# A change to a kernel

A Trainium2 kernel in raw Bass. Each change is traced through the code before it is run; then its result is given, and at the end why.

## The inputs

From the reference program:

~~~python
D_MODEL = 1024
BATCH = 1
SEQ = 256
DEPTH = 1
A_HEADS = 4
A_HEAD_DIM = 128
A_WIDTH = A_HEADS * A_HEAD_DIM
A_CHUNK = 128
B_WIDTH = 512
B_KERNEL = 31
C_HEADS = 8
C_NOPE = 64
C_ROPE = 32
C_QK_DIM = C_NOPE + C_ROPE
C_VDIM = 64
C_Q_RANK = 384
C_KV_RANK = 256
Q_BLOCK = 128
ROPE_THETA = 10000.0
N_BRANCHES = 3
N_EXPERTS = 16
EXPERT_FF = 1536
CAPACITY_FACTOR = 2
EPS = 1e-6
IN_SIZES = (
    A_WIDTH,
    A_WIDTH,
    A_WIDTH,
    A_WIDTH,
    4 * A_HEADS,
    2 * B_WIDTH,
    C_Q_RANK,
    C_KV_RANK,
    C_ROPE,
    N_BRANCHES * D_MODEL,
)
IN_WIDTH = int(sum(IN_SIZES))
IN_OFFSETS = tuple(int(o) for o in np.cumsum(IN_SIZES)[:-1])
GDN_HEADS = 4
GDN_DK = 128
GDN_DV = 128
HG_HEADS = 4
HG_DK = 128
HG_DV = 128
GDN_QK = GDN_HEADS * GDN_DK
GDN_V = GDN_HEADS * GDN_DV
HG_K = HG_HEADS * HG_DK
HG_V = HG_HEADS * HG_DV
D_MIX = GDN_V + HG_V
D_IN = 2 * GDN_QK + 2 * GDN_V + 2 * GDN_HEADS + 2 * HG_K + 2 * HG_V
CONV_K = 4
CHUNK = 64
N_EXPERTS_2 = 64
TOP_K = 8
def setup_inputs(seed=0):
    out = dict(first_inputs(seed))
    for name, value in second_inputs(seed + 1).items():
        if name != "x":
            out[name + "_2"] = value
    return out
def setup_inputs(seed=0):
    import zlib
    import numpy as np
    out = dict(_drawn_inputs(seed))
    spreads = {}
    factors = {'conv_ln_b': 8.355,
     'cq_norm_g': 6.627,
     'ckv_norm_g': 3.955,
     'q_norm_g': 7.836,
     'k_norm_g': 4.671,
     'norm1_w_2': 3.488,
     'gdn_norm_w_2': 23.901,
     'hg_lb_2': 4.297,
     'hg_norm_w_2': 21.193,
     'final_norm_w_2': 8.706,
     'a_norm_g': 7.57,
     'conv_b': 5.151,
     'conv_ln_g': 8.0,
     'ffn_norm_g': 5.501,
     'norm2_w_2': 7.29,
     'router_bias_2': 5.324}
    for name, (base, spread) in spreads.items():
        noise = np.random.default_rng([zlib.crc32(name.encode()), seed]).standard_normal(out[name].shape)
        drawn = base * np.exp(spread * noise) if base else spread * noise
        out[name] = __import__('jax').numpy.asarray(drawn.astype(out[name].dtype))
    for name, factor in factors.items():
        out[name] = (out[name] * factor).astype(out[name].dtype)
    return out
~~~

## The kernel

This version passes the check below. Parts that the changes do not touch are left out, as marked.

~~~python
from contextlib import ExitStack
import numpy as np
import concourse.bass as bass
from concourse import mybir
from concourse.alu_op_type import AluOpType as ALU
F32 = mybir.dt.float32
F32R = mybir.dt.float32r
ACT = mybir.ActivationFunctionType
AX = mybir.AxisListType
P = 128
S = 256
TT = S // P
D = 1024
KD = D // P
# ... lines 15 to 20 stand in the diff
CQR, CKR = 384, 256
# ... lines 22 to 50 left out
N_PIECES = 43 + 24 + 18 * E1 + 21 + 3
# ... lines 52 to 64 left out
def build(nc, x_in, stream_in, experts_in, vec_in, cst_in, finw_in, out, order, e1_groups=E1 // 4):
    ctx = ExitStack()
    with ctx:
# ... lines 68 to 70 left out
        def sem(name):
            if name not in sems:
                sems[name] = ctx.enter_context(nc.semaphore(name))
            return sems[name]
# ... lines 75 to 78 left out
        ring, ring_r = zip(*(twice(f"piece{i}", PC) for i in range(SLOTS)))
        x_t = sb("x_t", TT * D).ap().rearrange("p (t d) -> p t d", t=TT)
        xn_t = sb("xn_t", TT * D).ap().rearrange("p (t d) -> p t d", t=TT)
        xnT = sb("xnT", KD * S).ap().rearrange("p (k s) -> p k s", k=KD)
# ... lines 83 to 86 left out
        WORK = 16420
        work, work_r = (v.ap() for v in twice("work", WORK))
        bank = [ctx.enter_context(nc.psum_tensor(f"bank{i}", [P, 512], F32)).ap() for i in range(8)]
# ... lines 90 to 95 left out
        ident, ones, tri = C("ident"), C("ones"), C("tri")
        def cols(base, at, *dims):
            n = int(np.prod(dims))
            v = base[:, at:at + n]
            if len(dims) == 2:
                v = v.rearrange("p (a b) -> p a b", a=dims[0])
            if len(dims) == 3:
                v = v.rearrange("p (a b c) -> p a b c", a=dims[0], b=dims[1])
            if len(dims) == 4:
                v = v.rearrange("p (a b c d) -> p a b c d", a=dims[0], b=dims[1], c=dims[2])
            return v
        def spread(v, n):
            return v.unsqueeze(2).to_broadcast([v.shape[0], v.shape[1], n])
        def repeated(v, n):
            return v.unsqueeze(1).to_broadcast([v.shape[0], n, v.shape[1]])
        modc, cact = small[:, 192:240], small[:, 240:248]
        diagonal = cols(sb("diagonal", 2 * P).ap(), 0, 2, P)
# ... lines 113 to 120 left out
        def full(name):
            return products[name][1:]
        def was_emptied(name):
            return bank_emptied[products[name][0]], turns[name]
        def emptied(name):
            return bank_emptied[products[name][0]]
        def held(name):
            return bank[products[name][0]]
        class Steps:
            def __init__(self, eng, s):
                self.eng, self.s, self.n = eng, s, 0
            def mark(self, ins):
                ins.then_inc(self.s, 1)
                self.n += 1
                return self.n
            def settle(self, n=None):
                self.eng.wait_ge(self.s, self.n if n is None else n)
            def link(self, ins):
                self.mark(ins)
                self.settle()
        landed = [sem(f"landed{i}") for i in range(SLOTS)]
        piece_used = sem("piece_used")
# ... lines 143 to 148 left out
        w0 = 0
        cT = cols(work, w0, 5, S)
        hT = cols(work, w0, 4, S)
# ... lines 152 to 155 left out
        v_ext = cols(work, w0, TT, AH, AD + 1)
# ... lines 157 to 163 stand in the diff
        qk_t = cols(work, w0, TT, 2 * CH, CQK)
# ... lines 165 to 169 left out
        qkT = cols(work, w0, 2 * CH, S)
# ... lines 171 to 175 left out
        rows = {r: work[0:64, w0 + S * i:w0 + S * (i + 1)] for i, r in enumerate((0, 1, 3, 4, 5))}
# ... lines 177 to 186 stand in the diff
        smax, ssum, den = small[:, 128:144], small[:, 144:160], small[:, 160:162]
        w0 = 0
# ... lines 189 to 212 left out
        w0 = 0
# ... lines 214 to 238 left out
        w0 = 2 * TT * D
# ... lines 240 to 287 left out
        def _(pe):
# ... lines 289 to 296 stand in the diff
                    products[name] = (products[name][0], piece_used, len(order))
            def fill(name, readers=1):
                b = len(products) % 8
                products[name] = (b, bank_full[b], None)
                if to_empty[b]:
                    pe.wait_ge(bank_emptied[b], to_empty[b])
                to_empty[b] += readers
                turns[name] = to_empty[b]
                return bank[b]
# ... lines 306 to 310 left out
            def turn(name, blocks, readers=1):
                ps = fill(name, readers)
                for i, (src, n) in enumerate(blocks):
                    m = src.shape[1]
                    last = pe.transpose(ps[0:m, i * n:(i + 1) * n], src, ident[0:n, 0:n])
                complete(last, name)
# ... lines 317 to 324 left out
            def feature_major(name, blocks=2):
                w = cols(piece(name), 0, KD, S)
                ps = fill(name)
                for b in range(blocks):
                    for k in range(KD):
# ... lines 330 to 346 stand in the diff
                    for hk in range(2):
# ... lines 348 to 350 left out
            def project(name, src):
                outs = [(t, n, fill(f"{name}{t}{n}")) for t in range(TT) for n in range(2)]
                for q in range(4):
                    w = cols(piece(f"{name}{q}"), 0, 2, 1024)
                    for t, n, ps in outs:
                        for kk in range(2):
                            k = 2 * q + kk
                            last = pe.matmul(ps, src[:, k, t * P:(t + 1) * P],
                                             w[:, kk, n * 512:(n + 1) * 512],
                                             start=(k == 0), stop=(k == KD - 1))
# ... lines 361 to 370 stand in the diff
                for kb in range(TT):
                    last = pe.matmul(ps[r:r + 64, 0:S], vc_t[:, kb, h, :], probT[h % 2][:, kb, :],
                                     start=(kb == 0), stop=(kb == TT - 1))
                if h % 2:
                    complete(last, f"o{h // 2}")
            def memory(h):
# ... lines 377 to 379 left out
                for d in range(2):
                    ps = fill(f"mem{h}{d}")
                    for t in range(TT):
                        for n, (c, kt) in enumerate(parts[d][t]):
                            last = pe.matmul(ps[:, t * (AD + 1):(t + 1) * (AD + 1)], w[:, c:c + P],
                                             v_ext[:, kt, h, :], start=(n == 0),
# ... lines 386 to 401 stand in the diff
            ps = fill("gates_a")
            for half in range(2):
                for k in range(KD):
                    last = pe.matmul(ps[0:64, half * S:(half + 1) * S],
                                     w[:, k, half * 64:half * 64 + 64], xnT[:, k, :],
                                     start=(k == 0), stop=(k == KD - 1))
# ... lines 408 to 419 stand in the diff
                turn(f"ckvT{t}", [(c_t[:, t, CQR + i * P:CQR + (i + 1) * P], P) for i in range(2)])
# ... lines 421 to 439 left out
            ps = fill("conv_sum")
# ... lines 441 to 457 stand in the diff
                for t in range(TT):
# ... lines 459 to 468 stand in the diff
            for i, r in enumerate((2, 4)):
# ... lines 470 to 473 left out
            for h in range(AH):
# ... lines 475 to 481 left out
                for t in range(TT):
                    last = pe.matmul(ps[:, t * S:(t + 1) * S], fqk[:, 2 * h + 1, t * P:(t + 1) * P],
# ... lines 484 to 505 stand in the diff
# ... lines 506 to 516 left out
            pe.wait_ge(sem("merged_ready"), 4)
# ... lines 518 to 542 left out
            def drain_banks():
# ... lines 544 to 551 stand in the diff
# ... lines 552 to 611 left out
            if e1_groups > 1:
                with pe.Fori(0, e1_groups - 1) as it:
# ... lines 614 to 620 stand in the diff
            for half in range(2):
                for k in range(KD):
                    last = pe.matmul(ps[0:32, half * S:(half + 1) * S], w[:, k, half * 32:half * 32 + 32],
                                     xnT[:, k, :], start=(k == 0), stop=(k == KD - 1))
# ... lines 625 to 632 stand in the diff
# ... lines 633 to 642 left out
                for half in range(2):
# ... lines 644 to 647 left out
# ... lines 648 to 655 stand in the diff
# ... lines 656 to 679 left out
            for i in range(4):
                ps = fill(f"l2{i}")
                for b in range(2):
# ... lines 683 to 689 stand in the diff
# ... lines 690 to 702 left out
            for n in range(1, LEVELS):
# ... lines 704 to 723 left out
                for half in range(2):
                    ps = fill(f"XU{n}{half}")
                    for i in range(4 * half, 4 * half + 4):
                        last = pe.matmul(ps[:, (i % 4) * P:(i % 4 + 1) * P], Xi[:, i, :], Ui[:, i, :],
# ... lines 728 to 734 stand in the diff
# ... lines 735 to 747 left out
# ... lines 748 to 754 stand in the diff
                    turn(f"oo{t}{half}", [(o_t[:, t, (4 * half + i) * P:(4 * half + i + 1) * P], P)
# ... lines 756 to 773 left out
# ... lines 774 to 781 stand in the diff
# ... lines 782 to 924 left out
        def _(act):
# ... lines 926 to 931 left out
            def square_sums(n, updates=0):
                for t in range(TT):
                    if updates:
                        act.wait_ge(sem("x_updated"), TT * (updates - 1) + t + 1)
                    steps.mark(act.activation(xn_t[:, t, :], x_t[:, t, :], ACT.Square,
# ... lines 937 to 942 stand in the diff
            act.activation(cact, V("c"), ACT.Sigmoid).then_inc(sem("c_sig"), 1)
            for j in range(4):
                act.wait_ge(*full(f"F{j + 1}"))
                act.activation(sig_u[:, j, :], held(f"F{j + 1}")[:, S:2 * S],
                               ACT.Sigmoid).then_inc(sem("glu_gate"), 1)
# ... lines 948 to 952 left out
            for i in range(3):
                act.wait_ge(*was_emptied(f"lat{i}"))
# ... lines 955 to 959 left out
            for h in range(AH):
# ... lines 961 to 966 stand in the diff
                    ins = act.activation(v_ext[:, t, 2 * i:2 * i + 2, 0:AD],
                                         cols(held(f"vo{i}"), t * S, 2, AD), ACT.Copy)
                ins.then_inc(emptied(f"vo{i}"), 1)
            for i in range(2):
                act.wait_ge(*full(f"vo{i + 2}"))
                act.activation(so_t[:, :, S * i:S * (i + 1)], cols(held(f"vo{i + 2}"), 0, TT, S),
                               ACT.Sigmoid).then_inc(emptied(f"vo{i + 2}"), 1)
# ... lines 974 to 977 left out
            for t in range(TT):
                for i, (a, b) in enumerate(((0, CQR), (CQR, CQR + CKR))):
                    n = steps.mark(act.activation(c_t[:, t, a:b], c_t[:, t, a:b], ACT.Copy,
# ... lines 981 to 986 stand in the diff
            for half in range(2):
                for t in range(TT):
                    act.wait_ge(*full(f"uq{t}{half}"))
                    act.activation(qk_t[:, t, 4 * half:4 * half + 4, :],
                                   cols(held(f"uq{t}{half}"), 0, 4, CQK),
                                   ACT.Copy).then_inc(emptied(f"uq{t}{half}"), 1)
# ... lines 993 to 996 left out
            for t in range(TT):
                for half in range(2):
# ... lines 999 to 1002 left out
                    act.activation(vc_t[:, t, 4 * half:4 * half + 4, :], kv[:, :, CN:CN + CV],
                                   ACT.Copy).then_inc(emptied(f"ukv{t}{half}"), 1)
            steps.settle()
            for half in range(2):
                for t in range(TT):
                    act.wait_ge(*was_emptied(f"uq{t}{half}"))
# ... lines 1009 to 1032 stand in the diff
                    act.wait_ge(*full(f"o{h // 2 - 1}"))
# ... lines 1034 to 1042 left out
            for h in range(CH):
# ... lines 1044 to 1051 left out
                act.nop().then_inc(emptied(f"sc{h}"), 1)
# ... lines 1053 to 1083 stand in the diff
            act.activation(aff, aff, ACT.Exp).then_inc(sem("affinity_exp"), 1)
            act.wait_ge(sem("x_normed"), 2)
            act.activation(xn_high, xn_t, ACT.Copy).then_inc(sem("xn_high_ready"), 1)
# ... lines 1087 to 1161 left out
            for i in range(2):
                act.wait_ge(*was_emptied(f"S{i + 1}"))
            act.nop().then_inc(sem("gates_by_act"), 1)
            act.preload_act_table_set("silu_and_others")
# ... lines 1166 to 1171 stand in the diff
                    ins = act.activation(iB[:, 4 * t + 2 * i:4 * t + 2 * i + 2, :],
                                         cols(held(f"U{i}"), t * S, 2, P), ACT.Copy)
                ins.then_inc(emptied(f"U{i}"), 1)
# ... lines 1175 to 1185 left out
            for n in range(1, 9):
                act.wait_ge(sem("level_args"), n)
                act.activation(hE, hE, ACT.Exp).then_inc(sem("level_exps"), 1)
                if n <= 6:
                    name = f"S{n + 4}"
                    act.wait_ge(*full(name))
                    act.activation(pad2[:, 2 * (n - 1):2 * n, CONV2 - 1:], cols(held(name), 0, 2, S),
# ... lines 1193 to 1198 stand in the diff
                act.activation(z_gate[:, :, S * i:S * (i + 1)], cols(held(f"U{i + 2}"), 0, TT, S),
# ... lines 1200 to 1336 left out
        def _(dve):
# ... lines 1338 to 1351 left out
            def read_turned(name, gain):
                for t in range(TT):
                    for hk in range(2):
                        dve.wait_ge(*full(f"{name}{t}{hk}"))
                        steps.link(tt(xnT[:, 4 * hk:4 * hk + 4, t * P:(t + 1) * P],
                                      cols(held(f"{name}{t}{hk}"), 0, 4, P),
# ... lines 1358 to 1373 stand in the diff
            tt(cact, cact, V("c"), ALU.mult).then_inc(sem("c_ready"), 1)
# ... lines 1375 to 1443 left out
            dve.nop().then_inc(sem("heads_roped"), 1)
# ... lines 1445 to 1448 left out
# ... lines 1449 to 1455 stand in the diff
# ... lines 1456 to 1459 left out
            for h in range(CH + 1):
# ... lines 1461 to 1466 left out
                if h:
                    g = h - 1
                    dve.wait_ge(sem("probs_summed"), g + 1)
# ... lines 1470 to 1477 stand in the diff
                for d in range(2):
# ... lines 1479 to 1503 left out
            for h in range(AH + 1):
                if h < AH:
# ... lines 1506 to 1523 left out
# ... lines 1524 to 1530 stand in the diff
# ... lines 1531 to 1538 left out
            for i in range(2):
                dve.wait_ge(*was_emptied(f"vo{i + 2}"))
# ... lines 1541 to 1547 stand in the diff
                dve.wait_ge(*full(f"memT{t}"))
                steps.link(tt(hT[:, :, t * P:(t + 1) * P], cols(held(f"memT{t}"), 0, 4, P),
# ... lines 1550 to 1572 stand in the diff
# ... lines 1573 to 1648 left out
            def read_modulated(name, weight, shift, scale):
                steps.link(stt(scol1, scale, 1.0, weight, ALU.add, ALU.mult))
                dve.nop().then_inc(sem("scales_ready"), 1)
                for t in range(TT):
# ... lines 1653 to 1657 left out
                    tt(out_, out_, spread(shift[:, 0:4], P), ALU.add).then_inc(sem("xnT_ready"), 1)
# ... lines 1659 to 1661 left out
# ... lines 1662 to 1670 stand in the diff
            ts(oml, lb, -1.0, 1.0, ALU.mult, ALU.add).then_inc(sem("oml_ready"), 1)
            dve.wait_ge(*was_emptied("rows2"))
# ... lines 1673 to 1777 left out
# ... lines 1778 to 1784 stand in the diff
# ... lines 1785 to 1823 left out
# ... lines 1824 to 1830 stand in the diff
# ... lines 1831 to 1837 left out
            for i in range(4):
# ... lines 1839 to 1845 stand in the diff
# ... lines 1846 to 2006 left out
            for t in range(TT):
                dve.wait_ge(sem("rstd_ready"), 4 + t + 1)
                stt(xn_t[:, t, :], x_t[:, t, :], rstd[:, t:t + 1], finw, ALU.mult,
# ... lines 2010 to 2015 stand in the diff
                pool.wait_ge(piece_used, it * 72 + max(first1 + 6 + 18 * (j - 2), first1 + 12 if j == 2 else 1))
# ... lines 2017 to 2030 left out
            for j in range(1, 4):
# ... lines 2032 to 2037 stand in the diff
                        pool.wait_ge(sem("U_ready"), 2)
                    else:
                        pool.wait_ge(*full(f"X{n - 1}{i}"))
# ... lines 2041 to 2045 left out
            nc.gpsimd.tensor_tensor(x_low, xn_t, x_high, ALU.subtract).then_inc(sem("x_low_ready"), 1)
        @block.sync
        def _(sp):
            sp.dma_start(x_t, x_in.rearrange("o (t p) d -> p (o t) d", p=P)).then_inc(inputs_landed, 16)
# ... lines 2050 to 2070 stand in the diff
                if g < N_GROUPS:
                    slots = GROUPS[g][1]
                    if slots[-1] // 8 >= rounds_known:
                        rounds_known = slots[-1] // 8 + 1
                        sp.wait_ge(sem("owners_known"), rounds_known)
# ... lines 2076 to 2131 left out
    ada = a["w_ada_2"][0]
# ... lines 2133 to 2211 left out
    order = []
    n_pieces = kw.pop("n_pieces")
# ... lines 2214 to 2233 left out
    order = make(nc, n_pieces=N_PIECES)
# ... lines 2235 to 2237 left out
~~~

## The check

Each version is built for the chip and then run in the instruction-level simulator with its race detector on. The run must end, and the outputs must be finite and agree with the reference within bounds. A version can fail by a data race, a semaphore race, a deadlock, NaN or inf, wrong values, a read of memory that it has not written, or a refusal by the build. The simulator fills memory that was never written with NaN and refuses most reads of bytes that still belong to an earlier tile.

## Change 1, to the kernel above

~~~diff
--- before.py
+++ after.py
@@ -15,6 +15,14 @@
 EPS = 1e-6
 PC = 2048
 SLOTS = 12
+N_MIX1, MIX1_SLOTS = 59, 9
+LATER = [(N_MIX1 - 9 + i) % 9 for i in range(5)] + [9, 10, 11] + [(N_MIX1 - 4 + i) % 9 for i in range(4)]
+def slot_of(n):
+    return n % MIX1_SLOTS if n < N_MIX1 else LATER[(n - N_MIX1) % SLOTS]
+def landings(n):
+    if n < N_MIX1:
+        return n // MIX1_SLOTS + 1
+    return sum(1 for i in range(N_MIX1) if i % MIX1_SLOTS == slot_of(n)) + (n - N_MIX1) // SLOTS + 1
 AH, AD = 4, 128
 BW, BK = 512, 31
 CH, CQK, CN, CR, CV = 8, 96, 64, 32, 64
@@ -157,7 +165,7 @@
         w0 += TT * AH * (AD + 1)
         so_t = cols(work, w0, TT, AH * AD)
         w0 += TT * AH * AD
-        gsig, gtmp = cols(work, w0, 3, 512), cols(work, w0 + 1536, 2, 512)
+        gtmp = cols(work, w0 + 1536, 2, 512)
         u_pad = cols(work, w0, 4, S + BK - 1)
         w0 += 4 * (S + BK - 1)
         sig_u = cols(work, w0, 4, S)
@@ -177,10 +185,8 @@
         rows[2] = rows[0]
         w0 += 5 * S
         assert w0 <= WORK, w0
-        at_gates = 5 * S + 8 * S + TT * (AH * (AD + 1) + AH * AD) + 5 * 512
-        gate_high = [work_r[:, a:a + PC] for a in (at_gates, at_gates + PC, 13 * S)]
-        gx_high, gx_low = (cols(work_r, at_gates + PC * (2 + i), KD, S) for i in range(2))
-        assert at_gates + 4 * PC <= WORK
+        def branch_gate(i, j):
+            return ring[MIX1_SLOTS + i].ap()[:, 512 * j:512 * (j + 1)]
         ones_row = C("ones", 0, 1).to_broadcast([P, S])
         rs_c, ss_c, hss, hrs = small[:, 4:8], small[:, 8:12], small[:, 16:24], small[:, 24:32]
         qkss, qkrs, acol, fcol = small[:, 32:64], small[:, 64:96], small[:, 96:112], small[:, 112:128]
@@ -289,8 +295,8 @@
             def piece(name):
                 n = len(order)
                 order.append(name)
-                pe.wait_ge(landed[n % SLOTS], 16 * (n // SLOTS + 1))
-                return ring[n % SLOTS].ap()
+                pe.wait_ge(landed[slot_of(n)], 16 * landings(n))
+                return ring[slot_of(n)].ap()
             def release(ins, name=None):
                 ins.then_inc(piece_used, 1)
                 if name:
@@ -330,17 +336,14 @@
                         last = pe.matmul(ps[:, b * S:(b + 1) * S], w[:, k, b * P:(b + 1) * P],
                                          xnT[:, k, :], start=(k == 0), stop=(k == KD - 1))
                 release(last, name)
-            def feature_major_by_parts(name, n, w_high):
-                piece(name)
-                pe.wait_ge(sem("gate_rest"), n)
-                wh, wl = cols(w_high, 0, KD, S), cols(ring_r[(len(order) - 1) % SLOTS].ap(), 0, KD, S)
-                ps = fill(name)
-                for b in range(2):
-                    for k in range(KD):
-                        for i, (w, x) in enumerate(((wh, gx_high), (wh, gx_low), (wl, gx_high))):
-                            last = pe.matmul(ps[:, b * S:(b + 1) * S], w[:, k, b * P:(b + 1) * P], x[:, k, :],
-                                             start=(k == 0 and i == 0), stop=(k == KD - 1 and i == 2))
-                release(last, name)
+            def half_of(name, b):
+                w = cols(piece(name) if b == 0 else ring[slot_of(order.index(name))].ap(), 0, KD, S)
+                ps = fill(name) if b == 0 else held(name)
+                for k in range(KD):
+                    last = pe.matmul(ps[:, b * S:(b + 1) * S], w[:, k, b * P:(b + 1) * P], xnT[:, k, :],
+                                     start=(k == 0), stop=(k == KD - 1))
+                if b:
+                    release(last, name)
             def turn_x(name, n):
                 pe.wait_ge(sem("x_normed"), n)
                 for t in range(TT):
@@ -361,10 +364,11 @@
                         if q == 3 and (t, n) != (1, 1):
                             complete(last, f"{name}{t}{n}")
                     release(last, f"{name}11" if q == 3 else None)
-            def attend(h):
+            def turn_probs(h):
                 pe.wait_ge(sem("probs_ready"), h + 1)
                 turn(f"pT{h}", [(prob[h % 2][:, t, kb * P:(kb + 1) * P], P)
                                 for kb in range(TT) for t in range(TT)])
+            def attend(h):
                 pe.wait_ge(sem("probsT_ready"), h + 1)
                 ps = fill(f"o{h // 2}") if h % 2 == 0 else held(f"o{h // 2}")
                 r = 64 * (h % 2)
@@ -386,16 +390,19 @@
                                              stop=(n == len(parts[d][t]) - 1))
                     complete(last, f"mem{h}{d}")
             modulated = [0]
-            def modulate(count):
-                for _ in range(count):
-                    name = f"ada{modulated[0]}"
-                    modulated[0] += 1
-                    w = cols(piece(name), 0, KD, S)
-                    ps = fill(name)
-                    for k in range(KD):
-                        last = pe.matmul(ps[:, 0:S], cact[:, k:k + 1].to_broadcast([P, P]), w[:, k, :],
-                                         start=(k == 0), stop=(k == KD - 1))
-                    release(last, name)
+            def modulate():
+                i = modulated[0]
+                modulated[0] += 1
+                n = len(order)
+                order.append(f"ada{i}")
+                pe.wait_ge(sem("modulation_summed"), i + 1)
+                name = f"mod{i // 4}"
+                ps = fill(name) if i % 4 == 0 else held(name)
+                for b in range(2):
+                    c = 2 * (i % 4) + b
+                    last = pe.matmul(ps[:, c:c + 1], ring[slot_of(n)].ap()[:, b * P:(b + 1) * P], ones[:, 0:1],
+                                     start=True, stop=True)
+                release(last, name if i % 4 == 3 else None)
             pe.wait_ge(inputs_landed, 48)
             turn_x("xT", 1)
             w = cols(piece("F0"), 0, KD, S)
@@ -408,12 +415,22 @@
             release(last, "gates_a")
             for i in range(1, 5):
                 feature_major(f"F{i}")
+                if i == 3:
+                    modulate()
             for i, n in enumerate((256, 256, 160)):
                 token_major(f"lat{i}", n)
+                if i != 1:
+                    modulate()
             for i in range(5, 9):
                 feature_major(f"F{i}")
+                if i % 2 == 0:
+                    modulate()
             for i in range(4):
                 token_major(f"vo{i}", 256)
+                if i % 2:
+                    modulate()
+            feature_major("g00")
+            modulate()
             pe.wait_ge(sem("latents_normed"), 1)
             for t in range(TT):
                 turn(f"cqT{t}", [(c_t[:, t, i * P:(i + 1) * P], P) for i in range(3)])
@@ -441,17 +458,23 @@
             for j in range(4):
                 last = pe.matmul(ps[:, 0:S], ones, uc[:, j, :], start=(j == 0), stop=(j == 3))
             complete(last, "conv_sum")
-            pe.wait_ge(sem("c_ready"), 1)
-            modulate(6)
+            feature_major("g01")
+            modulate()
+            feature_major("g02")
+            modulate()
+            half_of("g10", 0)
+            modulate()
+            modulate()
+            pe.wait_ge(sem("heads_roped"), 1)
+            for g in range(4):
+                for t in range(TT):
+                    turn(f"hT{g}{t}", [(qk_t[:, t, 4 * g + i, :], P) for i in range(4)])
+            half_of("g10", 1)
             pe.wait_ge(sem("conv_squared"), 1)
             ps = fill("conv_var")
             for j in range(4):
                 last = pe.matmul(ps[:, 0:S], ones, usq[:, j, :], start=(j == 0), stop=(j == 3))
             complete(last, "conv_var")
-            pe.wait_ge(sem("heads_roped"), 1)
-            for g in range(4):
-                for t in range(TT):
-                    turn(f"hT{g}{t}", [(qk_t[:, t, 4 * g + i, :], P) for i in range(4)])
             pe.wait_ge(sem("headsT_ready"), 8)
             for h in range(CH):
                 ps = fill(f"sc{h}")
@@ -459,10 +482,15 @@
                     last = pe.matmul(ps[:, t * S:(t + 1) * S], qkT[0:CQK, h, t * P:(t + 1) * P],
                                      qkT[0:CQK, CH + h, :], start=True, stop=True)
                 complete(last, f"sc{h}")
-                if h % 2:
-                    modulate(1)
+                if h:
+                    turn_probs(h - 1)
+                half_of(("g11", "g12", "g20", "g21")[h // 2], h % 2)
                 if h:
                     attend(h - 1)
+            turn_probs(CH - 1)
+            half_of("g22", 0)
+            for _ in range(4):
+                modulate()
             attend(CH - 1)
             pe.wait_ge(sem("gate_rows"), 1)
             ps = fill("gate_cols")
@@ -484,22 +512,17 @@
                                      fqk[:, 2 * h, :], start=True, stop=True)
                 complete(last, f"kq{h}")
                 if h:
-                    modulate(1)
+                    half_of(*(("g22", 1), ("g30", 0), ("g30", 1))[h - 1])
                     memory(h - 1)
-            modulate(1)
+            half_of("g31", 0)
             memory(AH - 1)
-            modulate(2)
+            half_of("g31", 1)
+            feature_major("g32")
             pe.wait_ge(sem("memory_normed"), 1)
             for t in range(TT):
                 turn(f"memT{t}", [(h_t[:, t, h, :], P) for h in range(AH)])
             for j in range(4):
-                for i in range(3):
-                    if j == 0:
-                        feature_major(f"g{j}{i}")
-                    else:
-                        feature_major_by_parts(f"g{j}{i}", 3 * (j - 1) + i + 1, gate_high[i])
                 if j == 0:
-                    pe.wait_ge(sem("gx_low"), 1)
                     pe.wait_ge(sem("conv_out"), 1)
                     pe.wait_ge(sem("memT_ready"), 2)
                     pe.wait_ge(sem("oT_ready"), 4)
@@ -544,8 +567,8 @@
                 for b in range(8):
                     pe.wait_ge(bank_emptied[b], to_empty[b])
             def piece_in_loop(n, it, rounds):
-                pe.wait_ge(landed[n % SLOTS], it * (16 * rounds) + 16 * (n // SLOTS + 1))
-                return ring[n % SLOTS].ap()
+                pe.wait_ge(landed[slot_of(n)], it * (16 * rounds) + 16 * landings(n))
+                return ring[slot_of(n)].ap()
             drain_banks()
             first1 = len(order)
             pe.nop().then_inc(sem("scattered"), 1)
@@ -614,7 +637,6 @@
                     group1(it, False)
             group1(e1_groups - 1, True)
             pe.wait_ge(sem("scatter_read"), 4 * e1_groups + 1)
-            modulate(2)
             turn_x("xV", 3)
             w = cols(piece("S0"), 0, KD, S)
             ps = fill("rows2")
@@ -625,8 +647,11 @@
             release(last, "rows2")
             for i in range(1, 5):
                 feature_major(f"S{i}")
+                if i % 2 == 0:
+                    modulate()
             for i in range(2):
                 token_major(f"U{i}", S)
+                modulate()
             def weighted_keys(n):
                 if n:
                     pe.wait_ge(sem("level_ready"), n)
@@ -648,8 +673,12 @@
                     complete(last, f"hl{n}{half}")
             for i in range(5, 11):
                 feature_major(f"S{i}")
+                if i == 5:
+                    modulate()
                 if i >= 6:
                     weighted_keys(i - 6)
+                for _ in range({6: 1, 7: 2}.get(i, 0)):
+                    modulate()
             for i in range(2, 6):
                 token_major(f"U{i}", S)
                 weighted_keys(i + 3)
@@ -683,7 +712,6 @@
                     last = pe.matmul(ps[:, b * S:(b + 1) * S], ones, qk_ss[:, 2 * i + b, :],
                                      start=True, stop=True)
                 complete(last, f"l2{i}")
-            modulate(3)
             pe.wait_ge(sem("qk_unit"), 1)
             for h in range(GH):
                 ps = fill(f"kk{h}")
@@ -728,7 +756,6 @@
                                          start=True, stop=True)
                     complete(last, f"XU{n}{half}")
             pe.wait_ge(sem("U_ready"), 2 * LEVELS)
-            modulate(1)
             pe.wait_ge(sem("vb_ready"), 1)
             def per_head(name, terms):
                 ps = fill(name)
@@ -748,7 +775,6 @@
             per_head("wS", lambda h: [(wT[:, h, :], S1[:, h, :])])
             pe.wait_ge(sem("vnew_ready"), 1)
             per_head("oA1", lambda h: [(qd[:, h, :], S1[:, h, :]), (attnT[:, 2 * h + 1, :], vnew[:, h, :])])
-            modulate(2)
             pe.wait_ge(sem("o_ready"), 1)
             for t in range(TT):
                 for half in range(2):
@@ -774,8 +800,8 @@
             drain_banks()
             first2 = len(order)
             def next_piece(n):
-                pe.wait_ge(landed[n % SLOTS], 16 * (n // SLOTS + 1))
-                return ring[n % SLOTS].ap()
+                pe.wait_ge(landed[slot_of(n)], 16 * landings(n))
+                return ring[slot_of(n)].ap()
             order.extend(["sha", "shb", "shd"])
             for part in range(2):
                 w = cols(next_piece(first2 + part), 0, 4, 2 * DE)
@@ -937,6 +963,13 @@
                                               accum_out=sq_sum[:, t:t + 1]))
                 steps.settle()
                 inverse_root(rstd, sq_sum, D).then_inc(sem("rstd_ready"), 1)
+            def read_modulation(q):
+                act.wait_ge(*full(f"mod{q}"))
+                act.activation(modc[:, 8 * q:8 * q + 8], held(f"mod{q}")[:, 0:8],
+                               ACT.Copy).then_inc(emptied(f"mod{q}"), 1)
+            def read_gate(i, j):
+                act.wait_ge(*full(f"g{j}{i}"))
+                act.activation(branch_gate(i, j), held(f"g{j}{i}"), ACT.Copy).then_inc(emptied(f"g{j}{i}"), 1)
             act.preload_act_table_set("natural_log_exp_and_others")
             square_sums(1)
             act.preload_act_table_set("sigmoid_and_others")
@@ -961,6 +994,8 @@
                 act.wait_ge(*full(f"F{h + 5}"))
                 act.activation(fqk[:, 2 * h:2 * h + 2, :], cols(held(f"F{h + 5}"), 0, 2, S),
                                ACT.Copy).then_inc(emptied(f"F{h + 5}"), 1)
+                if h == 1:
+                    read_modulation(0)
             for i in range(2):
                 act.wait_ge(*full(f"vo{i}"))
                 for t in range(TT):
@@ -981,6 +1016,8 @@
                                                   scale=rs_c[:, 2 * i + t:2 * i + t + 1]))
             steps.settle()
             act.nop().then_inc(sem("latents_normed"), 1)
+            read_gate(0, 0)
+            read_modulation(1)
             act.wait_ge(sem("forget_abs"), 1)
             steps.link(act.activation(rows[4], rows[4], ACT.Exp, scale=-1.0))
             act.activation(rows[4], rows[4], ACT.Ln, bias=1.0).then_inc(sem("forget_log"), 1)
@@ -1009,24 +1046,28 @@
             act.activation(qk_sq, qk_t, ACT.Square).then_inc(sem("heads_squared"), 1)
             act.wait_ge(sem("head_sums"), 1)
             inverse_root(qkrs, qkss, CQK).then_inc(sem("head_rstd"), 1)
+            read_gate(1, 0)
+            read_gate(2, 0)
+            read_modulation(2)
+            for g in range(4):
+                for t in range(TT):
+                    act.wait_ge(*full(f"hT{g}{t}"))
+                    ins = act.activation(qkT[0:CQK, 4 * g:4 * g + 4, t * P:(t + 1) * P],
+                                         cols(held(f"hT{g}{t}"), 0, 4, P)[0:CQK], ACT.Copy)
+                    ins.then_inc(emptied(f"hT{g}{t}"), 1)
+            for g in range(4):
+                for t in range(TT):
+                    act.wait_ge(*was_emptied(f"hT{g}{t}"))
+            act.nop().then_inc(sem("headsT_ready"), 8)
             act.wait_ge(sem("conv_centred"), 1)
             act.activation(usq, uc, ACT.Square).then_inc(sem("conv_squared"), 1)
+            read_gate(0, 1)
             act.wait_ge(*full("conv_var"))
             steps.link(act.activation(usq[:, 0, :], held("conv_var")[:, 0:S], ACT.Ln, scale=1.0 / BW,
                                       bias=C("eps")))
             steps.link(act.activation(usq[:, 0, :], usq[:, 0, :], ACT.Exp, scale=-0.5))
             act.nop().then_inc(emptied("conv_var"), 1)
             act.nop().then_inc(sem("conv_rstd"), 1)
-            for g in range(4):
-                for t in range(TT):
-                    act.wait_ge(*full(f"hT{g}{t}"))
-                    ins = act.activation(qkT[0:CQK, 4 * g:4 * g + 4, t * P:(t + 1) * P],
-                                         cols(held(f"hT{g}{t}"), 0, 4, P)[0:CQK], ACT.Copy)
-                    ins.then_inc(emptied(f"hT{g}{t}"), 1)
-            for g in range(4):
-                for t in range(TT):
-                    act.wait_ge(*was_emptied(f"hT{g}{t}"))
-            act.nop().then_inc(sem("headsT_ready"), 8)
             def read_attention(h):
                 act.wait_ge(*full(f"pT{h}"))
                 if h >= 2:
@@ -1053,31 +1094,31 @@
                 act.nop().then_inc(sem("probs_summed"), 1)
                 if h:
                     read_attention(h - 1)
+                if h % 2:
+                    read_gate(*((1, 1), (2, 1), (0, 2), (1, 2))[h // 2])
             read_attention(CH - 1)
+            read_modulation(3)
             act.wait_ge(sem("floor_rows"), 1)
             act.activation(rows[4], rows[4], ACT.Exp, scale=-1.0).then_inc(sem("gate_rows"), 1)
             for h in range(AH):
                 act.wait_ge(sem("weight_args"), h + 1)
                 act.activation(warg[h % 2], warg[h % 2], ACT.Exp).then_inc(sem("weight_exps"), 1)
+                if h == 2:
+                    read_gate(2, 2)
+            read_gate(0, 3)
             act.wait_ge(sem("memory_sums"), 1)
             inverse_root(hrs, hss, AD).then_inc(sem("memory_rstd"), 1)
             act.preload_act_table_set("sigmoid_and_others")
             act.wait_ge(sem("conv_affine"), 1)
             act.activation(usq, uc, ACT.Sigmoid).then_inc(sem("conv_sig"), 1)
-            act.wait_ge(*full("memT1"))
-            act.activation(gx_high, xnT, ACT.Copy).then_inc(sem("gx_high"), 1)
-            for j in range(4):
-                for i in range(3):
-                    act.wait_ge(*full(f"g{j}{i}"))
-                    if j:
-                        act.wait_ge(sem("merged_ready"), j)
-                    steps.link(act.activation(gsig[:, i, :], held(f"g{j}{i}"), ACT.Sigmoid))
-                    act.nop().then_inc(emptied(f"g{j}{i}"), 1)
-                    act.nop().then_inc(sem("branch_gate"), 1)
-                    if j < 3:
-                        n = order.index(f"g{j + 1}{i}")
-                        act.wait_ge(landed[n % SLOTS], 16 * (n // SLOTS + 1))
-                        act.activation(gate_high[i], ring[n % SLOTS].ap(), ACT.Copy).then_inc(sem("gate_high"), 1)
+            for i in range(3):
+                if i:
+                    act.wait_ge(*full(f"g3{i}"))
+                    act.activation(branch_gate(i, 3), held(f"g3{i}"), ACT.Sigmoid).then_inc(emptied(f"g3{i}"), 1)
+                for j in range(3 if i else 4):
+                    act.wait_ge(*was_emptied(f"g{j}{i}"))
+                early = ring[MIX1_SLOTS + i].ap()[:, 0:(1536 if i else PC)]
+                act.activation(early, early, ACT.Sigmoid).then_inc(sem("branch_gates"), 1)
             act.preload_act_table_set("natural_log_exp_and_others")
             square_sums(2, updates=1)
             act.wait_ge(sem("logits_shifted"), 1)
@@ -1166,6 +1207,7 @@
             for i in range(2):
                 put(f"S{i + 3}", wide(hq)[:, 512 * i:512 * (i + 1)], func=ACT.Silu)
             act.nop().then_inc(sem("gates_by_act"), 1)
+            read_modulation(4)
             for i in range(2):
                 act.wait_ge(*full(f"U{i}"))
                 for t in range(TT):
@@ -1193,6 +1235,7 @@
                                    ACT.Copy).then_inc(emptied(name), 1)
                 if n == 2:
                     put("hx", wide(ATx))
+                    read_modulation(5)
             act.preload_act_table_set("silu_and_others")
             for i in range(4):
                 act.wait_ge(*full(f"U{i + 2}"))
@@ -1358,16 +1401,6 @@
                                       spread(gain[:, 4 * hk:4 * hk + 4], P), ALU.mult))
                         dve.nop().then_inc(emptied(f"{name}{t}{hk}"), 1)
                         dve.nop().then_inc(sem("xnT_ready"), 1)
-            read_parts = [0]
-            def read_modulation(count):
-                for _ in range(count):
-                    i = read_parts[0]
-                    read_parts[0] += 1
-                    dve.wait_ge(*full(f"ada{i}"))
-                    tt(diagonal, cols(held(f"ada{i}"), 0, 2, P), repeated(ident, 2),
-                       ALU.mult).then_inc(emptied(f"ada{i}"), 1)
-                    dve.wait_ge(*was_emptied(f"ada{i}"))
-                    steps.link(dve.tensor_reduce(modc[:, 2 * i:2 * i + 2], diagonal, AX.X, ALU.add))
             scale_x(1)
             read_turned("xT", V("mix_g"))
             dve.wait_ge(sem("c_sig"), 1)
@@ -1449,7 +1482,6 @@
             steps.settle()
             dve.nop().then_inc(emptied("conv_sum"), 1)
             dve.nop().then_inc(sem("conv_centred"), 1)
-            read_modulation(6)
             dve.wait_ge(sem("conv_rstd"), 1)
             steps.link(tt(uc, uc, usq[:, 0:1, :].to_broadcast([P, 4, S]), ALU.mult))
             for j in range(4):
@@ -1470,8 +1502,6 @@
                     steps.link(dve.reciprocal(ssum[:, 2 * g:2 * g + 2], ssum[:, 2 * g:2 * g + 2]))
                     steps.link(tt(prob[g % 2], prob[g % 2], spread(ssum[:, 2 * g:2 * g + 2], S), ALU.mult))
                     dve.nop().then_inc(sem("probs_ready"), 1)
-                if h < CH and h % 2:
-                    read_modulation(1)
             dve.wait_ge(*full("gate_cols"))
             gc = held("gate_cols")[:, 0:256].rearrange("p (i t r) -> p i t r", i=2, t=TT)
             for i, o in enumerate((acol, fcol)):
@@ -1524,7 +1554,6 @@
                     dve.nop().then_inc(sem("weights_ready"), 1)
                 if h:
                     combine(h - 1)
-                    read_modulation(1)
             hv = h_t.rearrange("p t h d -> p (t h) d")
             h_sq = cols(warg[0], 0, 6, AD), cols(warg[1], 0, 2, AD)
             steps.mark(tt(h_sq[0], hv[:, 0:6, :], hv[:, 0:6, :], ALU.mult))
@@ -1541,7 +1570,6 @@
             steps.link(tt(h_t.rearrange("p t h d -> p (t h d)"), h_t.rearrange("p t h d -> p (t h d)"),
                           so_t.rearrange("p t d -> p (t d)"), ALU.mult))
             dve.nop().then_inc(sem("memory_normed"), 1)
-            read_modulation(2)
             dve.wait_ge(sem("conv_sig"), 1)
             tt(uc, uc, usq, ALU.mult).then_inc(sem("conv_out"), 1)
             for t in range(TT):
@@ -1550,23 +1578,17 @@
                               spread(V("a_g"), P), ALU.mult))
                 dve.nop().then_inc(emptied(f"memT{t}"), 1)
                 dve.nop().then_inc(sem("memT_ready"), 1)
-            dve.wait_ge(sem("gx_high"), 1)
-            tt(gx_low, xnT, gx_high, ALU.subtract).then_inc(sem("gx_low"), 1)
             for j in range(4):
                 for i in range(3):
                     dve.wait_ge(*full(f"y{j}{i}_"))
-                    dve.wait_ge(sem("branch_gate"), 3 * j + i + 1)
+                    dve.wait_ge(sem("branch_gates"), i + 1)
+                    dve.wait_ge(*was_emptied(f"g{j}{i}"))
                     mj = merged[:, 2 * j:2 * j + 2, :].rearrange("p b s -> p (b s)")
-                    steps.link(tt(mj if i == 0 else gtmp[:, i - 1, :], gsig[:, i, :], held(f"y{j}{i}_"),
+                    steps.link(tt(mj if i == 0 else gtmp[:, i - 1, :], branch_gate(i, j), held(f"y{j}{i}_"),
                                   ALU.mult))
                     dve.nop().then_inc(emptied(f"y{j}{i}_"), 1)
                     if i:
                         steps.link(tt(mj, mj, gtmp[:, i - 1, :], ALU.add))
-                    if j < 3:
-                        n = order.index(f"g{j + 1}{i}")
-                        dve.wait_ge(sem("gate_high"), 3 * j + i + 1)
-                        tt(ring_r[n % SLOTS].ap(), ring[n % SLOTS].ap(), gate_high[i],
-                           ALU.subtract).then_inc(sem("gate_rest"), 1)
                 dve.nop().then_inc(sem("merged_ready"), 1)
             for t in range(TT):
                 for n in range(2):
@@ -1662,9 +1684,10 @@
             tt(lb, V("lb0"), V("lb1"), ALU.subtract).then_inc(sem("lb_diff"), 1)
             steps.mark(dve.memset(pad2[:, :, 0:CONV2 - 1], 0.0))
             scale_x(3)
+            for q in range(4):
+                dve.wait_ge(*was_emptied(f"mod{q}"))
             steps.link(tt(modc[:, 0:32], modc[:, 0:32], V("b_ada", 0, 32), ALU.add))
             read_modulated("xV", V("n1w"), modc[:, 0:8], modc[:, 8:16])
-            read_modulation(2)
             steps.mark(dve.memset(wide(hQ), 0.0))
             steps.mark(dve.memset(wide(hK), 0.0))
             dve.wait_ge(sem("gates_by_act"), GATES_BY_ACT["lb"])
@@ -1778,7 +1801,6 @@
             steps.mark(tt(k, k, r[:, 4 * S:8 * S], ALU.mult))
             steps.settle()
             dve.nop().then_inc(sem("qk_unit"), 1)
-            read_modulation(3)
             steps.link(tt(LT, attnT, dec, ALU.mult))
             for h in range(GH):
                 dve.wait_ge(*full(f"kk{h}"))
@@ -1824,7 +1846,6 @@
             steps.settle()
             steps.link(tt(kbe, k_t[:, 4:8, :], spread(ecol, P), ALU.mult))
             dve.nop().then_inc(sem("vb_ready"), 1)
-            read_modulation(1)
             dve.wait_ge(*full("wS"))
             steps.link(tt(vnew, uu[:, 4:8, :], cols(held("wS"), 0, 4, P), ALU.subtract))
             dve.nop().then_inc(emptied("wS"), 1)
@@ -1839,7 +1860,8 @@
                 dve.wait_ge(*was_emptied(f"U{i + 2}"))
             steps.link(tt(wide(o_t), wide(o_t), wide(z_gate), ALU.mult))
             dve.nop().then_inc(sem("o_ready"), 1)
-            read_modulation(2)
+            for q in (4, 5):
+                dve.wait_ge(*was_emptied(f"mod{q}"))
             tt(modc[:, 32:48], modc[:, 32:48], V("b_ada", 32, 48), ALU.add).then_inc(sem("mod_ready"), 1)
             for t in range(TT):
                 for half in range(2):
@@ -2010,6 +2032,19 @@
                     ALU.mult).then_inc(sem("out_ready"), 1)
         @block.gpsimd
         def _(pool):
+            steps = Steps(pool, sem("pool_steps"))
+            def sum_modulation(first, n_parts):
+                for i in range(first, first + n_parts):
+                    n = order.index(f"ada{i}")
+                    pool.wait_ge(landed[slot_of(n)], 16 * landings(n))
+                    w = cols(ring[slot_of(n)].ap(), 0, KD, S)
+                    steps.link(nc.gpsimd.tensor_tensor(w, w, spread(cact, S), ALU.mult))
+                    steps.link(nc.gpsimd.tensor_tensor(w[:, 0:4, :], w[:, 0:4, :], w[:, 4:8, :], ALU.add))
+                    steps.link(nc.gpsimd.tensor_tensor(w[:, 0:2, :], w[:, 0:2, :], w[:, 2:4, :], ALU.add))
+                    ins = nc.gpsimd.tensor_tensor(w[:, 0, :], w[:, 0, :], w[:, 1, :], ALU.add)
+                    ins.then_inc(sem("modulation_summed"), 1)
+            pool.wait_ge(sem("c_ready"), 1)
+            sum_modulation(0, 16)
             pool.wait_ge(sem("xg_read"), KD)
             first1 = order.index("e0gu0")
             def load_tokens(it, j):
@@ -2032,6 +2067,7 @@
                 load_tokens(e1_groups - 1, j)
                 if j == 1:
                     load_back(e1_groups - 1)
+            sum_modulation(16, 8)
             for n in range(1, LEVELS):
                 for i in range(2):
                     if n == 1:
@@ -2050,21 +2086,33 @@
             sp.dma_start(cst, cst_in).then_inc(inputs_landed, 16)
             sp.dma_start(vec, vec_in).then_inc(inputs_landed, 16)
             n_pieces = len(order)
-            for n in range(min(SLOTS, n_pieces)):
-                sp.dma_start(ring[n % SLOTS].ap(), stream_in[n]).then_inc(landed[n % SLOTS], 16)
-            full_rounds = n_pieces // SLOTS
-            if full_rounds > 1:
-                with sp.Fori(1, full_rounds) as i:
-                    for s in range(SLOTS):
-                        sp.wait_ge(piece_used, i * SLOTS + (s + 1 - SLOTS))
-                        sp.dma_start(ring[s].ap(), stream_in[i * SLOTS + s]).then_inc(landed[s], 16)
-            for n in range(max(full_rounds, 1) * SLOTS, n_pieces):
+            assert order.index("e0gu0") == N_MIX1
+            for n in range(N_MIX1):
+                if n >= MIX1_SLOTS:
+                    sp.wait_ge(piece_used, n + 1 - MIX1_SLOTS)
+                sp.dma_start(ring[slot_of(n)].ap(), stream_in[n]).then_inc(landed[slot_of(n)], 16)
+            for m in range(SLOTS):
+                if m < 5:
+                    sp.wait_ge(piece_used, N_MIX1 - 9 + m + 1)
+                elif m < 8:
+                    sp.wait_ge(sem("merged_ready"), 4)
+                else:
+                    sp.wait_ge(piece_used, N_MIX1 - 4 + (m - 8) + 1)
+                n = N_MIX1 + m
+                sp.dma_start(ring[slot_of(n)].ap(), stream_in[n]).then_inc(landed[slot_of(n)], 16)
+            full_rounds = (n_pieces - N_MIX1) // SLOTS
+            with sp.Fori(1, full_rounds) as i:
+                for m in range(SLOTS):
+                    sp.wait_ge(piece_used, i * SLOTS + (N_MIX1 + m + 1 - SLOTS))
+                    sp.dma_start(ring[LATER[m]].ap(), stream_in[i * SLOTS + (N_MIX1 + m)]
+                                 ).then_inc(landed[LATER[m]], 16)
+            for n in range(N_MIX1 + full_rounds * SLOTS, n_pieces):
                 sp.wait_ge(piece_used, n + 1 - SLOTS)
-                sp.dma_start(ring[n % SLOTS].ap(), stream_in[n]).then_inc(landed[n % SLOTS], 16)
+                sp.dma_start(ring[slot_of(n)].ap(), stream_in[n]).then_inc(landed[slot_of(n)], 16)
             def expert_piece(n, s, part):
                 e = sp.value_load(owner[0:1, s:s + 1], min_val=0, max_val=E2 - 1)
                 sp.wait_ge(piece_used, n + 1 - SLOTS)
-                sp.dma_start(ring[n % SLOTS].ap(), experts_in[e * 3 + part]).then_inc(landed[n % SLOTS], 16)
+                sp.dma_start(ring[slot_of(n)].ap(), experts_in[e * 3 + part]).then_inc(landed[slot_of(n)], 16)
             rounds_known = 0
             n = n_pieces
             for g in range(N_GROUPS + 1):
~~~

### Trace

1. The diff, hunk by hunk.
- Constants: 59 first-mixer pieces on slots 0-8; slots 9-11 are spare; `LATER` orders the rest; `landings` counts landings per slot.
- Buffers: `gsig`, `gate_high`, `gx_high`, `gx_low` go; `branch_gate(i, j)` names 512 columns of slot 9+i.
- PE: `piece` uses `slot_of`; `feature_major_by_parts` becomes `half_of`; `attend` is split into `turn_probs` and `attend`; `modulate` makes one-column products into a shared `mod{q}` bank. Calls are scattered; the `hT` turns move ahead of `conv_var` and inside `g10`.
- ACT: `read_modulation` and `read_gate` are new; the `hT` copies move up; one sigmoid pass replaces twelve.
- DVE: `read_modulation` goes; waits on `mod{q}` appear.
- Pool: `sum_modulation` for 16, later 8 pieces.
- SP: new loading loops.

2. Piece numbers. F0-F3 are 0-3, ada0 4, F4 5, lat0 6, ada1 7, lat1 8, lat2 9, ada2 10, F5 11, F6 12, ada3 13, F7 14, F8 15, ada4 16, vo0 17, vo1 18, ada5 19, vo2 20, vo3 21, ada6 22, g00 23, ada7 24. An unprinted number m of pieces may follow. Then g01 is 25+m, ada8 26+m, g02 27+m, ada9 28+m, g10 29+m, ada10 30+m, ada11 31+m. The old `N_PIECES` leads with 43, and 43 + 16 = 59, which agrees with `assert order.index("e0gu0") == N_MIX1`.

3. Slots and landings. Piece 58 is on slot 58 % 9 = 4. `LATER` is 5,6,7,8,0 for pieces 50-54, then 9,10,11, then 1,2,3,4 for 55-58. All 12 are distinct. Piece 59 uses slot 5, whose first-mixer pieces are 5,14,...,50, six of them, so `landings(59)` = 7. That holds. The 72-piece loop covers six rounds of 12, so the landing step still fits.

4. Is the new Pool arithmetic legal? It works on ring SBUF only, each step linked through `pool_steps`, in place or on disjoint halves. `cact` is ready after `c_ready`. PE waits `modulation_summed` i+1 before reading the row. This closes.

5. Do eight `start=True` columns in one `mod` bank spoil each other? The Trainium skill's PSUM page says the flag clears bits over the bank, not data, and each column is a whole product of one matmul. Earlier columns stay. This closes.

6. Do the early `mod` banks cycle? `mod0` is filled at ada0, after F3. F4, lat0-2, F5, F6 are six fills, then ada3 releases it; F7 is the seventh and F8 the eighth, back on its bank. ACT empties `mod0` at `if h == 1: read_modulation(0)`, after F5 and F6. At ada3's release `len(order)` is 14 and fourteen pieces have been released, so `full("mod0")` is reachable. `mod1` is filled at ada4; vo0-3 and g00 make five, ada7 releases with 25 of 25. This one closes too.

7. The middle stretch breaks that pattern. `half_of("g10", 0)` appends g10 to `order` and fills a bank but releases nothing; the release stands under `if b:`. Two `modulate()` calls follow, and ada11 (i % 4 == 3) does `release(last, name...)`, which records `(products[name][0], piece_used, len(order))`. At that moment `len(order)` is 32+m. How many increments has `piece_used` then? Pieces 0 to 28+m give 29+m, and ada10 and ada11 give 31+m. So `full("mod2")` asks for 32+m, one more than exists. The missing increment is g10's own, at `half_of("g10", 1)`.

8. Does ACT need it before PE gets there? ACT runs `read_gate(1, 0)`, `read_gate(2, 0)`, `read_modulation(2)`, and only then the eight `hT` copies. It stops in `act.wait_ge(*full("mod2"))`. PE must first finish the eight `turn(f"hT{g}{t}", ...)` before `half_of("g10", 1)`.

9. Can PE pass all eight turns without ACT? Call g10's fill N. The fills before it are g02 at N-1, mod2 at N-2, g01 at N-3. ada9, ada10 and ada11 use `held(name)`, adding none. The `hT` fills are N+1 to N+8. N+6 (`hT21`) shares the bank of `mod2`, because `b = len(products) % 8`, and `fill` waits `bank_emptied[b]` up to `to_empty[b]`, which counts `mod2`'s reader. Only ACT's `read_modulation(2)` gives that. ACT waits for g10's release, which PE issues after `hT31`. The cycle is closed.

10. Even with the count aside, N+8 (`hT31`) takes g10's bank. It waits for `emptied("g10")`, given by `read_gate(0, 1)`, which waits for `full("g10")`, again set by the second half that comes later on PE. ACT also places that read after the `hT` copies. PE issues in order, so nothing bypasses this. Two independent cycles exist.

11. A further place: SP loads piece n when `piece_used` reaches n-8. For n = 38+m, the slot of g10, the threshold is 30+m, which ada10's increment meets while g10's second half is unread. That is an unordered overwrite, and g22 with its four `modulate()` calls has the same shape. The reading half of g10 is never reached, however, because PE is stuck at `hT21`; its first half was issued before ada10's release on the same in-order queue of matmuls.

12. Could the unprinted lines save it? `complete` and lines 421-439 are not shown, but m cancels from step 7, and the eight turns with their bank rule are printed. DVE reaches `heads_roped` before any conv wait in the new order, so PE does enter the turns.

13. Weighing. The wait cycle between PE at `hT21` and ACT at `mod2` is certain on every schedule. The overwrite of g10's slot is real, but its second access lies behind the hang. A detector that reports it earlier is the main alternative. The run is expected to stop with PE and ACT waiting on each other.

Verdict before the run: it deadlocks (chance of passing: 3 in 100).

### Result

The version deadlocked.

~~~text
DeadlockException: Deadlock detected!
simulate(): machine quiescent with 58 timeline(s) still parked — deadlock:
  core 0 I-10180: parked on SemWait { wait: SyncWait { sync_type: semaphore, id: 123, ant_name: Some("landed7"), wait_mode: sem_ge_imm, wait_value: Some(80), wait_reg: None }, receive_overhead_ns: 35 }
  core 0 I-10449: parked on SemWait { wait: SyncWait { sync_type: semaphore, id: 128, ant_name: Some("piece_used"), wait_mode: sem_ge_imm, wait_value: Some(35), wait_reg: None }, receive_overhead_ns: 0 }
  core 0 I-538: parked on SemWait { wait: SyncWait { sync_type: semaphore, id: 113, ant_name: Some("bank_emptied5"), wait_mode: sem_ge_imm, wait_value: Some(5), wait_reg: None }, receive_overhead_ns: 29 }
[cut]
~~~

## Trying a fix

Steps 7, 9 and 10 found this. `piece_used` at 35 is SP's wait for piece 43; passing piece 42 needed 34, so step 7's count gives m = 3 and `mod2` also asks for 35. `bank_emptied5` fits PE's wait at `hT21`, `landed7` at 80 Pool's for `ada15`. `g22` repeats the slip.

~~~diff
--- before.py
+++ after.py
@@ -463,5 +463,5 @@
             feature_major("g02")
             modulate()
-            half_of("g10", 0)
+            feature_major("g10")
             modulate()
             modulate()
@@ -470,5 +470,4 @@
                 for t in range(TT):
                     turn(f"hT{g}{t}", [(qk_t[:, t, 4 * g + i, :], P) for i in range(4)])
-            half_of("g10", 1)
             pe.wait_ge(sem("conv_squared"), 1)
             ps = fill("conv_var")
@@ -489,5 +488,5 @@
                     attend(h - 1)
             turn_probs(CH - 1)
-            half_of("g22", 0)
+            feature_major("g22")
             for _ in range(4):
                 modulate()
@@ -513,5 +512,6 @@
                 complete(last, f"kq{h}")
                 if h:
-                    half_of(*(("g22", 1), ("g30", 0), ("g30", 1))[h - 1])
+                    if h > 1:
+                        half_of("g30", h - 2)
                     memory(h - 1)
             half_of("g31", 0)
@@ -1049,4 +1049,5 @@
             read_gate(1, 0)
             read_gate(2, 0)
+            read_gate(0, 1)
             read_modulation(2)
             for g in range(4):
@@ -1062,5 +1063,4 @@
             act.wait_ge(sem("conv_centred"), 1)
             act.activation(usq, uc, ACT.Square).then_inc(sem("conv_squared"), 1)
-            read_gate(0, 1)
             act.wait_ge(*full("conv_var"))
             steps.link(act.activation(usq[:, 0, :], held("conv_var")[:, 0:S], ACT.Ln, scale=1.0 / BW,
@@ -1098,4 +1098,5 @@
                     read_gate(*((1, 1), (2, 1), (0, 2), (1, 2))[h // 2])
             read_attention(CH - 1)
+            read_gate(2, 2)
             read_modulation(3)
             act.wait_ge(sem("floor_rows"), 1)
@@ -1104,6 +1105,4 @@
                 act.wait_ge(sem("weight_args"), h + 1)
                 act.activation(warg[h % 2], warg[h % 2], ACT.Exp).then_inc(sem("weight_exps"), 1)
-                if h == 2:
-                    read_gate(2, 2)
             read_gate(0, 3)
             act.wait_ge(sem("memory_sums"), 1)
~~~

Both pieces are now released before the `ada` pieces behind them, so `full` counts and SP's slot thresholds agree, and piece order stays. ACT empties `g10` before the `hT` copies, so `hT31` gets its bank, and `g22` before `gate_rows`. What was never reached is the risk: the moved `hT` copies may overlap the convolution's buffers, and left-out fills in the memory loop and second mixer may close another bank cycle. A pass looks somewhat more likely than not. Chance of passing: 70 in 100.

The patched version passed the check.

The run confirms that the parked waits are gone and that no second fault showed in the moved `hT` copies or the left-out fills that the forecast guessed at; the patched version was not run on a chip. The patch cures the fault but gives up `g10`'s half behind the `hT` turns and `g22`'s half in the memory loop. No hunk was tested alone. The other split pieces have no release between their halves in the printed lines; three lines of `memory` are left out.

## Why change 1 failed

The deciding rule is the code's own: `release` records `piece_used` at `len(order)`, so the count holds only if every earlier piece has been released. Before the change `feature_major` and `feature_major_by_parts` each appended and released a gate piece in one call, which kept count and releases level and let SP's thresholds stand for free slots. A chip would hang too, since these are plain semaphore waits (not run).

The trace in hindsight. The forecast of the verdict was right. Steps 7 to 9 decided it, and their numbers hold.

Two asides are loose: in step 1, five sigmoid instructions, not one, replace the twelve; in step 4, the last of Pool's four steps is not linked through `pool_steps` but raises `modulation_summed`, which PE waits for.

Step 12 rested on left-out DVE lines for `heads_roped`; if the parked bank wait is `hT21`, PE did pass it. Step 10's second cycle is sound by the code but was not reached.

Step 11's overwrite: SP had got as far as piece 43, so it had already issued piece 41 into g10's slot; the unread second half never ran. The patched version lacks this fault, since g10 and g22 are each used and released in one call.

To carry over. When one piece's use is split in two and its release moves to the second half, check every release issued between the halves: a wait set from the length of the issue order counts the open piece, and the loader's threshold may already free its slot. Then check that the reader's wait does not stand before work that the second half needs.
